# A change to a kernel

A Trainium2 kernel in raw Bass. Each change is traced through the code before it is run; then its result is given, and at the end why.

## The inputs

From the reference program:

~~~python
D_MODEL = 1024
BATCH = 1
SEQ = 2048
DEPTH = 2
GRID_W = 64
CTX_LEN = 256
N_MIXERS = 2
N_A = (DEPTH + 1) // 2
N_B = DEPTH // 2
N_HEADS = 8
NOPE_DIM = 128
ROPE_DIM = 64
V_DIM = 128
Q_LORA = 384
KV_LORA = 256
ATTN_W = N_HEADS * V_DIM
MLA_IN = Q_LORA + KV_LORA + ROPE_DIM + ATTN_W
ROPE_BASE = 10000.0
Q_BLOCK = 128
CONV_W = D_MODEL
CONV_K = 31
CONV_PAD = CONV_K // 2
EPS = 1e-6
kernel_name = "hybrid_mla_conformer_prefix_dit"
_drawn_inputs = setup_inputs
def setup_inputs(seed: int = 0) -> dict:
    key = jax.random.key(seed)
    ks = iter(jax.random.split(key, 32))
    f32 = jnp.float32
    def nrm(shape, scale):
        return jax.random.normal(next(ks), shape, f32) * scale
    d = D_MODEL
    return {
        "x": nrm((BATCH, SEQ, d), 1.0),
        "c": nrm((BATCH, d), 1.0),
        "ctx": nrm((BATCH, CTX_LEN, d), 1.0),
        "c_ctx": nrm((d,), 1.0),
        "w_mod": nrm((DEPTH, d, 3 * d), 0.3 * d ** -0.5),
        "b_mod": nrm((DEPTH, 3 * d), 0.01),
        "g_pre": 1.0 + nrm((DEPTH, d), 0.02),
        "g_post": 1.0 + nrm((DEPTH, d), 0.02),
        "mla_w_in": nrm((N_A, d, MLA_IN), d ** -0.5),
        "mla_g_q": 1.0 + nrm((N_A, Q_LORA), 0.02),
        "mla_w_uq": nrm((N_A, Q_LORA, N_HEADS * (NOPE_DIM + ROPE_DIM)), Q_LORA ** -0.5),
        "mla_g_kv": 1.0 + nrm((N_A, KV_LORA), 0.02),
        "mla_w_ukv": nrm((N_A, KV_LORA, N_HEADS * (NOPE_DIM + V_DIM)), KV_LORA ** -0.5),
        "mla_w_o": nrm((N_A, ATTN_W, d), ATTN_W ** -0.5),
        "cv_w_in": nrm((N_B, d, 3 * CONV_W), d ** -0.5),
        "cv_w_dw": nrm((N_B, CONV_K, 1, CONV_W), CONV_K ** -0.5),
        "cv_b_dw": nrm((N_B, CONV_W), 0.01),
        "cv_g_ln": 1.0 + nrm((N_B, CONV_W), 0.02),
        "cv_b_ln": nrm((N_B, CONV_W), 0.01),
        "cv_w_o": nrm((N_B, CONV_W, d), CONV_W ** -0.5),
    }
def setup_inputs(seed=0):
    import zlib
    import numpy as np
    out = dict(_drawn_inputs(seed))
    spreads = {}
    factors = {'ctx': 5.01,
     'c_ctx': 3.106,
     'b_mod': 3.262,
     'g_pre': 8.0,
     'g_post': 8.0,
     'mla_g_q': 8.0,
     'mla_g_kv': 8.0,
     'cv_b_dw': 46.778,
     'cv_g_ln': 35.909,
     'cv_b_ln': 64.0}
    for name, (base, spread) in spreads.items():
        noise = np.random.default_rng([zlib.crc32(name.encode()), seed]).standard_normal(out[name].shape)
        drawn = base * np.exp(spread * noise) if base else spread * noise
        out[name] = __import__('jax').numpy.asarray(drawn.astype(out[name].dtype))
    for name, factor in factors.items():
        out[name] = (out[name] * factor).astype(out[name].dtype)
    return out
~~~

## The kernel

This version passes the check below. Parts that the changes do not touch are left out, as marked.

~~~python
import itertools
from contextlib import ExitStack
import numpy as np
import concourse.bass as bass
from concourse import mybir
F32 = mybir.dt.float32
F32R = mybir.dt.float32r
ALU = mybir.AluOpType
ACT = mybir.ActivationFunctionType
AXX = mybir.AxisListType.X
P = 128
D = 1024
KD = D // P
SEQ, CTX = 2048, 256
TOK = SEQ + CTX
BLK = 512
NBLK = SEQ // BLK
HEADS, NOPE, ROPE, VDIM = 8, 128, 64, 128
QL, KVL = 384, 256
KQ, KKV = QL // P, KVL // P
CONV_K, PAD = 31, 15
PHASES = 8
CCH = P // PHASES
NCOL = SEQ // PHASES
# ... lines 25 to 28 left out
NKT = TOK // P
NCHUNK = 5
MOD_TILES = 2 * 3 * KD
MOD_FIRST = 2 * KD
# ... lines 33 to 64 left out
def placed(nc, name, shape, dtype, at):
    with ExitStack() as st:
        if at:
            st.enter_context(nc.sbuf_tensor("to_" + name, [P, at // 4], F32))
        return st.enter_context(nc.sbuf_tensor(name, shape, dtype))
def load_first(nc, net, sp, pieces):
    for x in pieces:
        if x < 2 * NCHUNK:
            dst, src, sem = ((net.kr_raw, net.kr, net.s_krin), (net.k_raw, net.kn[0], net.s_k1))[x // NCHUNK]
            sp.dma_start(dst[:, chunk(x % NCHUNK)], src[:, chunk(x % NCHUNK)]).then_inc(sem, 16)
# ... lines 75 to 79 left out
def first_high(nc, net, act, step):
    if step == 0:
        act.wait_ge(net.s_krin, 16 * NCHUNK)
        nc.scalar.activation(net.krhi[:], net.kr_raw[:], ACT.Copy).then_inc(net.s_krhi, 1)
    if step == 1:
        act.wait_ge(net.s_k1, 16 * NCHUNK)
        for c in range(NCHUNK):
            nc.scalar.activation(net.khi[:, chunk(c)], net.k_raw[:, chunk(c)], ACT.Copy).then_inc(net.s_khi, 1)
    if step == 2:
        act.wait_ge(net.s_q[0], 48)
        nc.scalar.activation(net.qhi[:, 0], net.qst[:, 0], ACT.Copy).then_inc(net.s_qhi, 1)
        nc.scalar.activation(net.qr_hl[:, 0], net.qrst[:, 0], ACT.Copy).then_inc(net.s_qhi, 1)
# ... lines 92 to 108 left out
def heads_high(nc, net, act, p):
    act.wait_ge(net.s_o[p % 2], 16 * (p // 2 + 1))
    nc.scalar.activation(net.o_hi[:, p % 2], net.o_raw[:, p % 2], ACT.Copy).then_inc(net.s_ohi, 1)
# ... lines 112 to 115 left out
def w_o0_high(nc, net, act, k):
    act.wait_ge(net.s_w0[k], 16)
    nc.scalar.activation(net.w0hi[:, k], net.w0raw[:, k], ACT.Copy).then_inc(net.s_w0hi, 1)
# ... lines 119 to 122 left out
def root_mean(nc, net, out, sums, n):
    return nc.scalar.activation(out, sums, ACT.Sqrt, scale=1.0 / n, bias=net.eps[:])
# ... lines 125 to 128 left out
def scale_rows(nc, net, l, streams):
    scale = 3 * KD * l + KD
    return nc.vector.scalar_tensor_tensor(
        out=net.amul[:, l, :, 0:streams], in0=net.mod[:, scale:scale + KD, 0:streams], scalar=1.0,
        in1=net.gpre[:, l].unsqueeze(2).to_broadcast([P, KD, streams]), op0=ALU.add, op1=ALU.mult)
RAWS, GATES, QS, KEYS, VALS = (tuple(f"{n}{i}" for i in range(k)) for n, k in (("R", 6), ("G", 8), ("U", 6), ("K", 2), ("V", 2)))
CHUNKS = RAWS + GATES + QS + KEYS + VALS
# ... lines 136 to 153 left out
def front(nc, net):
    R = BLK // P
    MR = 7
    hid = [(net.x, b * BLK, R, 0) for b in range(NBLK)] + [(net.ctx, 0, CTX // P, 1)]
# ... lines 158 to 162 left out
    def outputs(t, name):
# ... lines 164 to 176 left out
        return [("val", tt, i, BLK, c) for tiles, c in ((R, False), (CTX // P, True))[:1 + end] for tt in range(tiles)]
# ... lines 178 to 190 left out
    with nc.cleanup_on_exit(), ExitStack() as st:
# ... lines 192 to 199 left out
        xt = sb("x", [P, R, D])
        xc = xt.rearrange("p r n -> p (r n)").rearrange("p (k n) -> p k n", k=KD)
        xr, rsx = sb("x_rows", [P, D]), sb("x_roots", [P, BLK])
# ... lines 203 to 215 left out
        t2 = sb("t2", [P, BLK])
        rob = sb("rob", [P, 2, BLK])
        c_row = sb("c_row", [1, D])
        squared = [ob[:, 0:2], ob[:, 2:4], rs[:], rob[:]]
        msum = sb("msum", [P, MOD_FIRST, 2])
        sx, rx = sb("sx", [P, R]), sb("rx", [P, R])
        gq, gkv = sb("gq", [P, KQ]), sb("gkv", [P, KKV])
# ... lines 223 to 228 stand in the diff
        s_c, s_again = net.sems("fr_c_in", 2), net.sems("fr_mod_again", 2)
        (s_small, s_gains, s_csilu, s_mdot, s_mod, s_amul, s_add, s_whi, s_wlo, s_ss, s_rt, s_rx, s_slice, s_h,
         s_hhi, s_hlo, s_out, s_eva, s_evd, s_sq, s_ssum, s_sum, s_root, s_rinv, s_xn, s_xhi, s_xlo, s_cs, s_rob,
         s_rope, s_kr, s_krot, s_const, s_xr, s_rxst, s_rxin, s_xsq, s_xadd, s_xroot, s_xinv) = (net.sem("fr_" + n) for n in (
             "small", "gains", "csilu", "mod_dot", "mod", "amul", "add", "whi", "wlo", "ss", "rt", "rx", "slice",
             "h", "hhi", "hlo", "out", "eva", "evd", "sq", "ssum", "sum", "root", "rinv", "xn", "xhi", "xlo", "cs_in",
             "rob", "rope", "kr_stored", "kr_read", "const", "x_rows_in", "x_roots_stored", "x_roots_in",
# ... lines 236 to 242 stand in the diff
            return net.mod_raw[:, i] if i < KD else wmod1[:, i - KD] if i < KD + MR else wmod2[:, 0]
        def after(t, name, names):
            p = ORDERS[t].index(name) - 1
            return p >= 0 and ORDERS[t][p] in names
        def w_slot(g):
# ... lines 248 to 259 left out
        def _(sp):
            def load_x(b, k):
                src, n, w = cols[b]
                if b:
                    sp.wait_ge(s_h, (b - 1) * KD + k + 1)
                sp.dma_start(xc[:, k, 0:w], src[k, :, n:n + w]).then_inc(s_xc[k], 16)
            def load_rows(b, r):
                src, n, tiles, _ = hid[b]
                i = R * (b - 1) + r
                if i:
                    sp.wait_ge(s_ss, i)
                rows = src[n:n + tiles * P, :].rearrange("(p r) d -> r p d", r=tiles)
                sp.dma_start(xr[:], rows[r]).then_inc(s_xr, 16)
            def store_roots(b):
                tiles = hid[b][2]
                sp.wait_ge(s_rx, b)
                sp.dma_start(net.x_roots[b:b + 1, 0:tiles * P].rearrange("o (p r) -> p (o r)", r=tiles), rx[:, 0:tiles]
                             ).then_inc(s_rxst, 16)
            def load_roots(b):
                w = width(b)
                sp.wait_ge(s_rxst, 16 * b)
                sp.wait_ge(s_h, b * KD)
                sp.dma_start(rsx[:, 0:w], net.x_roots[b:b + 1, 0:w].to_broadcast([P, w])).then_inc(s_rxin, 16)
            def load_w(g):
                name = seq[g][1]
                n = width_of(name)
                src = net.w_first[g] if g < KD else net.w_front[CHUNKS.index(name if name[0] != "C" else "R" + name[1]), :, 0:n]
                sp.dma_start(w_slot(g)[:, 0:n], src).then_inc(s_w[g % 3], 16)
# ... lines 288 to 300 left out
            def stores(g):
                t, name = seq[g]
                cols = slice(t * BLK, (t + 1) * BLK)
                for o, (kind, i, e, w, ctx) in enumerate(outs[g], first_out[g]):
                    if kind in ("R", "C"):
# ... lines 306 to 317 left out
                    if kind == "val":
                        dst = net.v[(NKT - CTX // P if ctx else t * R) + i, :, e * BLK:(e + 1) * BLK]
                    else:
                        dst = {"G": net.gate0, "nope": net.qn, "key": net.kn}[kind][i, :, to]
                    sp.dma_start(dst, ob[:, b, 0:w]).then_inc(s_st[b], 16)
# ... lines 323 to 326 left out
            for g, (t, name) in enumerate(seq):
                if g + 3 < NG:
                    sp.wait_ge(s_wlo, g + 1)
                    load_w(g + 3)
                if g < 3:
                    load_mod(g + 5)
# ... lines 333 to 340 stand in the diff
                        load_mod_again(i)
                if g in dot_at and 0 < dot_at[g] < MOD_FIRST - 1:
                    load_mod_again(dot_at[g] + 1)
                at = STEPS[t]
                if name == at["rope_in"]:
                    if t:
# ... lines 347 to 385 left out
        @block.tensor
        def _(pe):
            def block_sum():
                pe.wait_ge(s_c[0], 16)
                for half in range(2):
                    mm = nc.tensor.matmul(ps[:, half], net.ones[0:1, :], c_row[:, half * BLK:(half + 1) * BLK], start=True,
# ... lines 392 to 407 stand in the diff
                pe.wait_ge(s_wlo, k + 1)
                if k < KD - 1:
                    for o in outputs:
                        nc.tensor.matmul(ps[:, o], w(wlo, o), h0hi[:, k], start=False, stop=False)
                    pe.wait_ge(s_hlo, k + 1)
                    for o in outputs:
                        mm = nc.tensor.matmul(ps[:, o], w(whi, o), h0lo[:, k], start=False, stop=False)
                    mm.then_inc(s_slice, 1)
                    return
                pe.wait_ge(s_hlo, k + 1)
                for o in outputs:
                    nc.tensor.matmul(ps[:, o], w(wlo, o), h0hi[:, k], start=False, stop=False)
                    nc.tensor.matmul(ps[:, o], w(whi, o), h0lo[:, k], start=False, stop=True).then_inc(s_out, 1)
            def column_sum(t, which):
# ... lines 422 to 428 left out
                if which == "c":
                    nc.tensor.matmul(SUM[:, n % 2, 0:w], net.ones[:], ssum[:, 0:w], start=True, stop=True).then_inc(s_sum, 1)
                    return
                nc.tensor.matmul(SUM[:, n % 2, 0:w], ones_r[:], sum_hi[:, 0:w], start=True, stop=False)
                nc.tensor.matmul(SUM[:, n % 2, 0:w], ones_r[:], sum_lo[:, 0:w], start=False, stop=True).then_inc(s_sum, 1)
            pe.wait_ge(s_const, 3)
            block_sum()
            for g, (t, name) in enumerate(seq):
# ... lines 437 to 443 left out
                for o, (kind, i, e, w, ctx) in enumerate(outs[g], first_out[g]):
# ... lines 445 to 448 left out
                    out = ps[:, o % 4, 0:w]
                    if kind in ("R", "G", "C"):
                        hb = 0 if ctx else hs
                        for k in range(KD):
                            if ctx and i == 3:
                                pe.wait_ge(s_hlo, NBLK * KD + k + 1)
                            if kind == "R" and i == 3:
                                pe.wait_ge(s_hlo, t * KD + k + 1)
                            c = slice(k * P, (k + 1) * P)
                            mm = split3(nc, out, whi[:, ws, c], wlo[:, ws, c], hhi[hb][:, k, 0:w], hlo[hb][:, k, 0:w],
                                        k == 0, k == KD - 1)
                    elif kind == "val":
                        n = slice(i * P, (i + 1) * P)
                        for k in range(KKV):
                            c = slice(k * BLK, (k + 1) * BLK)
                            a, b = (chi[:, k, n], clo[:, k, n]) if ctx else (xhi[:, KV0 + k, n], xlo[:, KV0 + k, n])
                            mm = split3(nc, out, a, b, whi[:, ws, c], wlo[:, ws, c], k == 0, k == KKV - 1)
                    else:
                        kc, x0 = (KKV, KV0) if kind == "key" else (KQ, 0)
                        for k in range(kc):
                            c = slice((e * kc + k) * P, (e * kc + k + 1) * P)
                            a, b = (chi[:, k], clo[:, k]) if ctx else (xhi[:, x0 + k], xlo[:, x0 + k])
                            mm = split3(nc, out, whi[:, ws, c], wlo[:, ws, c], a, b, k == 0, k == kc - 1)
                    mm.then_inc(s_out, 1)
# ... lines 473 to 479 left out
        def _(act):
            def block_squares(r):
                act.wait_ge(s_xc[r], 16)
                nc.scalar.activation(squared[r], xc[:, 2 * r:2 * r + 2], ACT.Square).then_inc(s_xsq, 1)
            def squares(b, r):
                i = R * (b - 1) + r
                act.wait_ge(s_xr, 16 * (i + 1))
                nc.scalar.activation(xr[:], xr[:], ACT.Square, accum_out=sx[:, r:r + 1]).then_inc(s_ss, 1)
            def root_x(b):
                tiles = hid[b][2]
                act.wait_ge(s_ss, R * (b - 1) + tiles)
                if b > 1:
                    act.wait_ge(s_rxst, 16 * (b - 1))
                root_mean(nc, net, rx[:, 0:tiles], sx[:, 0:tiles], D).then_inc(s_rt, 1)
            def w_high(g):
# ... lines 495 to 500 left out
                nc.scalar.activation(whi[:, g % 3, 0:n], w_slot(g)[:, 0:n], ACT.Copy).then_inc(s_whi, 1)
            def hidden_high(b, k):
                s, n, w = hid[b][3], b * KD + k, width(b)
                act.wait_ge(s_h, n + 1)
# ... lines 505 to 510 left out
            def square(t, which):
                x0, kc, w = parts(which)
                if which == "c":
                    act.wait_ge(s_eva, evicted[out_at(t, "C4")])
                    act.wait_ge(s_xlo, 5 * NBLK)
                    src = rawc[:, 0:KKV]
                else:
# ... lines 518 to 520 left out
                    src = raw[:, x0:x0 + kc]
                nc.scalar.activation(xn[:, x0:x0 + kc, 0:w], src, ACT.Square).then_inc(s_sq, 1)
            def root(t, which):
# ... lines 524 to 527 left out
                root_mean(nc, net, rs[:, n % 2, 0:w], SUM[:, n % 2, 0:w], kc * P).then_inc(s_root, 1)
            def latent_high(t, which):
                x0, kc, w = parts(which)
                d = done_parts(t, which)
                if t and which != "c":
                    act.wait_ge(s_out, first_out[start_of[t]])
                for k in range(kc):
                    act.wait_ge(s_xn, d + k + 1)
# ... lines 536 to 542 stand in the diff
            for r in range(KD // 2):
                block_squares(r)
            act.wait_ge(s_small, SMALL)
# ... lines 546 to 554 stand in the diff
                at = STEPS[t]
                if g + 2 < NG:
                    w_high(g + 2)
                if g < KD - 1:
                    hidden_high(0, g + 1)
                if name in at["rows"]:
                    squares(t + 1, at["rows"].index(name))
# ... lines 562 to 593 left out
                for o, (kind, i, e, w, ctx) in enumerate(outs[g], first_out[g]):
# ... lines 595 to 597 left out
                    if kind == "R":
# ... lines 599 to 602 left out
                        dst, func = raw[:, i], ACT.Copy
                    elif kind == "C":
                        dst, func = rawc[:, i - KQ], ACT.Copy
                    else:
# ... lines 607 to 609 left out
                        dst, func = ob[:, b % 4, 0:w], ACT.Silu if kind == "G" else ACT.Copy
                    nc.scalar.activation(dst, ps[:, o if o < KD else o % 4, 0:w], func).then_inc(s_eva, 1)
                    if t == 0 and (kind, i) == ("R", 4):
                        square(t, "kv")
                    if t == 0 and (kind, i) == ("R", 2):
# ... lines 615 to 619 left out
        def _(dve):
            def inverse(b):
                tiles = hid[b][2]
                dve.wait_ge(s_rt, b)
                nc.vector.reciprocal(rx[:, 0:tiles], rx[:, 0:tiles]).then_inc(s_rx, 1)
            def block_statistics():
                add = lambda out, x, y: nc.vector.tensor_tensor(out, x, y, ALU.add).then_inc(s_xadd, 1)
                total = squared[0]
                for r in (1, 2):
                    dve.wait_ge(s_xsq, r + 1)
                    if r == 2:
                        dve.wait_ge(s_xadd, 1)
                    add(total, total, squared[r])
                dve.wait_ge(s_xadd, 2)
                add(total[:, 0], total[:, 0], total[:, 1])
# ... lines 635 to 643 stand in the diff
                    dve.wait_ge(s_xc[k // 2], 16)
                else:
                    dve.wait_ge(s_xc[k], 16 * (b + (k < KD // 2)))
                if k == 0 and b:
                    dve.wait_ge(s_rxin, 16 * b)
                    if s:
# ... lines 650 to 659 stand in the diff
                nc.vector.scalar_tensor_tensor(out=hlo[b % 2][:, k, 0:w], in0=tmp[:, n % 2, 0:w], scalar=mod[:, k, s:s + 1],
                                               in1=hhi[b % 2][:, k, 0:w].bitcast(F32), op0=ALU.add,
                                               op1=ALU.subtract).then_inc(s_hlo, 1)
            def w_low(g):
                n = width_of(seq[g][1])
                dve.wait_ge(s_whi, g + 1)
# ... lines 666 to 686 left out
            def latent_inverse(t, which):
                n, (_, _, w) = norm_of(t, which), parts(which)
                dve.wait_ge(s_root, n + 1)
                nc.vector.reciprocal(rs[:, n % 2, 0:w], rs[:, n % 2, 0:w]).then_inc(s_rinv, 1)
            def latent_norm(t, which):
                n, (x0, kc, w) = norm_of(t, which), parts(which)
                dve.wait_ge(s_rinv, n + 1)
                gain = gq if which == "q" else gkv
                for k in range(kc):
                    src = rawc[:, k] if which == "c" else raw[:, x0 + k]
                    nc.vector.scalar_tensor_tensor(out=xn[:, x0 + k, 0:w], in0=src, scalar=gain[:, k:k + 1],
                                                   in1=rs[:, n % 2, 0:w], op0=ALU.mult, op1=ALU.mult).then_inc(s_xn, 1)
# ... lines 699 to 705 left out
            def rotate(u, src, read):
# ... lines 707 to 710 left out
                nc.vector.stream_shuffle(t2[:], src, SHUFFLE).then_inc(s_rob, 1)
                nc.vector.tensor_tensor(rob[:, u % 2], src, cs[:, 0], ALU.mult).then_inc(read, 1)
                dve.wait_ge(s_rob, 2 * u + 1)
                nc.vector.tensor_tensor(t2[:], t2[:], cs[:, 1], ALU.mult).then_inc(s_rob, 1)
                dve.wait_ge(s_rob, 2 * u + 2)
                nc.vector.tensor_tensor(rob[:, u % 2], rob[:, u % 2], t2[:], ALU.add).then_inc(s_rope, 1)
            def dot(i, s, w):
                nc.vector.scalar_tensor_tensor(out=w, in0=w, scalar=1.0, in1=cond[s][:, 0:D], op0=ALU.mult, op1=ALU.mult,
                                               accum_out=msum[:, i, s:s + 1]).then_inc(s_mdot, 1)
            def modulation(s, k, n):
                part = lambda a: a.rearrange("p (a k) -> p a k", a=2)[:, :, k]
                nc.vector.tensor_tensor(part(mod[:, 0:MOD_FIRST, s]), part(msum[:, :, s]), part(net.bm[:, 0:MOD_FIRST]),
                                        ALU.add).then_inc(s_mod, 1)
                dve.wait_ge(s_mod, n)
                nc.vector.scalar_tensor_tensor(out=amul[:, 0, k, s], in0=part(mod[:, 0:MOD_FIRST, s])[:, 1], scalar=1.0,
                                               in1=net.gpre[:, 0, k], op0=ALU.add, op1=ALU.mult).then_inc(s_amul, 1)
            nc.vector.memset(net.eps[:], EPS).then_inc(s_const, 1)
            nc.vector.memset(net.ones[:], 1.0).then_inc(s_const, 1)
            dve.wait_ge(s_const, 2)
            nc.vector.tensor_copy(ones_r[:], net.ones[:]).then_inc(s_const, 1)
            def first_modulation(k):
# ... lines 732 to 744 stand in the diff
            w_low(1)
            for g, (t, name) in enumerate(seq):
                at = STEPS[t]
                if g < KD - 1:
# ... lines 749 to 755 stand in the diff
                    hidden_low(0, g + 1)
                if name == at["x_root"]:
                    inverse(t + 1)
                if t == LAST - 1 and name == "U4":
                    inverse(t + 2)
# ... lines 761 to 799 left out
                for o, (kind, i, e, w, ctx) in enumerate(outs[g], first_out[g]):
                    if by_dve[o]:
                        dve.wait_ge(s_out, o + 1)
                        rotate(roped[o] + t + 1, ps[:, o % 4], s_evd)
# ... lines 804 to 811 left out
def attention(nc, net):
# ... lines 813 to 821 left out
    NT = SEQ // P
    RB = BLK // P
    WO_HIGH, WO_LOW, POOL_LOW = 7, 2, 2
    with nc.cleanup_on_exit(), ExitStack() as st:
# ... lines 826 to 830 left out
        ss, rr, sx, rx = (to(n, [P, NT], 90112 + 4 * NT * i) for i, n in enumerate(("ss", "rr", "sx", "rx")))
# ... lines 832 to 854 left out
        ps = st.enter_context(nc.psum_tensor("at_ps", [P, 8, BLK], F32))
        S, T, O = ps[:, 0:NCHUNK], ps[:, NCHUNK:NCHUNK + 2], ps[:, NCHUNK + 2]
        yo, To = ps[:, 0:6].rearrange("p (n h) c -> p n (h c)", h=2), ps[:, 6:8]
# ... lines 858 to 869 left out
        (s_v, s_vhi, s_vlo, s_qk, s_mx, s_nmax, s_exp, s_rl, s_tr, s_hi, s_lo, s_mm, s_gden, s_og, s_recip, s_rlst,
         s_den) = (net.sem("at_" + n) for n in (
             "v_in", "vhi", "vlo", "qk", "mx", "nmax", "exp", "rl", "tr", "hi", "lo", "mm", "gden", "og", "recip",
# ... lines 873 to 878 left out
        (s_gpd, s_y, s_ss, s_rt, s_rs, s_tmp, s_x1, s_sx, s_rtx, s_rx, s_xn, s_To, s_hid,
         s_Tl) = (net.sem("ao_" + n) for n in (
             "gp", "y", "ss", "rt", "rs", "tmp", "x1", "sx", "rtx", "rx", "xn", "T", "h",
# ... lines 882 to 923 left out
        def load_v(sp, h):
            if isinstance(h, int):
                src = net.v[:, :, h * VDIM:(h + 1) * VDIM]
            else:
                src = net.v[:, :, bass.ds(h * VDIM, VDIM)]
            sp.dma_start(vst[:], src.rearrange("t p d -> p t d")).then_inc(s_v, 16)
        def load_mod(sp, b, r):
            src = net.w_mod[bass.ds(b + MOD_FIRST, 1)] if not isinstance(b, int) else net.w_mod[
                MOD_FIRST + b:MOD_FIRST + b + 1]
            sp.dma_start(wmod[:, r], src.rearrange("a p k c -> p (a k) c")).then_inc(s_wmod[r], 16)
        def spread_reciprocals(sp, h, j):
# ... lines 935 to 940 left out
            sp.dma_start(den[:], net.rl_row[0:1, :].to_broadcast([P, BLK])).then_inc(s_den, 16)
        @block.sync
        def _(sp):
# ... lines 944 to 952 left out
            def phase(h, j, last):
# ... lines 954 to 986 left out
            for j in range(NBH):
                phase(0, j, False)
            with sp.Fori(0, (HEADS - 2) // 3) as turn:
                for h in (turn * 3 + 1, turn * 3 + 2, turn * 3 + 3):
                    for j in range(NBH):
                        phase(h, j, False)
            for j in range(NBH):
                phase(HEADS - 1, j, True)
# ... lines 995 to 1004 left out
            sp.dma_start(gpd[:], net.gp_flat[0:1, :].to_broadcast([P, D])).then_inc(s_gpd, 16)
# ... lines 1006 to 1031 left out
        def _(pe):
# ... lines 1033 to 1051 left out
            def transposes(h, j, n):
# ... lines 1053 to 1059 left out
                for i in range(QT):
                    mm = nc.tensor.transpose(T[:, n % 2, i * P:(i + 1) * P], prob[:, j % 2, i, n * P:(n + 1) * P],
                                             net.ident[:])
                mm.then_inc(s_tr, 1)
# ... lines 1064 to 1076 left out
            def modulation_tile(h, j):
# ... lines 1078 to 1086 left out
                nc.tensor.matmul(macc[:, col], wmod[:, r, 0], net.ones[:, 0:1], start=True,
                                 stop=True).then_inc(s_mused, 1)
            def phase(h, j, with_scores=True):
                nh, nj = (h, j + 1) if j + 1 < NBH else (h + 1, 0)
                for i in range(QT):
                    for c in range(NCHUNK):
# ... lines 1093 to 1096 left out
                        if c in PAIRS_AFTER[i]:
                            pair(h, j, first_pair[i] + PAIRS_AFTER[i].index(c))
                            if not with_scores and first_pair[i] + PAIRS_AFTER[i].index(c) == GPT_AFTER:
                                pe.wait_ge(s_gp, 2)
                                nc.tensor.transpose(S[0:2 * KD, 0, 0:P], gp[:], net.ident[:]).then_inc(s_gpT, 1)
# ... lines 1102 to 1114 left out
            for j in range(NBH):
                phase(0, j)
            with pe.Fori(0, (HEADS - 2) // 3) as turn:
                for h in (turn * 3 + 1, turn * 3 + 2, turn * 3 + 3):
                    for j in range(NBH):
                        phase(h, j)
            for j in range(NBH):
                phase(HEADS - 1, j, j + 1 < NBH)
            for n in (NKT - 2, NKT - 1):
                values(HEADS - 1, NBH - 1, n)
            def turn(t, k):
# ... lines 1126 to 1131 left out
                for r in range(width(t) // P):
                    mm = nc.tensor.transpose(To[:, n % 2, r * P:(r + 1) * P],
                                             xn[:, t % 2 * RB + r, k * P:(k + 1) * P], net.ident[:])
                mm.then_inc(s_To, 1)
            for n in range(NT):
# ... lines 1137 to 1147 left out
                for h in range(2):
                    c = slice(h * BLK, (h + 1) * BLK)
                    for k in range(KD):
                        if n == 0:
                            pe.wait_ge(s_wlo_first if k < POOL_LOW else s_wlo, k + 1 if k < POOL_LOW else k + 1 - POOL_LOW)
                            mm = nc.tensor.matmul(yo[:, n, c], ohi[:, p, k, tok], wlo[:, k, c], start=False,
                                                  stop=k == KD - 1)
                        else:
                            mm = split3(nc, yo[:, n % 3, c], ohi[:, p, k, tok], olo[:, p, k, tok],
                                        whi[:, k, c], wlo[:, k, c], k == 0, k == KD - 1)
                    if h == 1:
                        mm.then_inc(s_y, 1)
# ... lines 1160 to 1165 left out
            for half in range(2):
                for k in range(half * HK, (half + 1) * HK):
                    mm = nc.tensor.transpose(yo[:, 1, k * P:(k + 1) * P], xn[:, (NT - 1) % (2 * RB), k * P:(k + 1) * P],
                                             net.ident[:])
                mm.then_inc(s_Tl, 1)
        @block.scalar
        def _(act):
            def k_high(h, c):
# ... lines 1174 to 1176 left out
                nc.scalar.activation(khi[:, chunk(c)], kst[:, chunk(c)], ACT.Copy).then_inc(s_khi, 1)
            def v_high(h, c):
# ... lines 1179 to 1181 left out
                nc.scalar.activation(vhi[:, c * KPV:(c + 1) * KPV], vst[:, c * KPV:(c + 1) * KPV],
                                     ACT.Copy).then_inc(s_vhi, 1)
            def q_high(h, j):
# ... lines 1185 to 1189 left out
                nc.scalar.activation(qhi[:, r], qst[:, r], ACT.Copy).then_inc(s_qhi, 1)
                nc.scalar.activation(qr[:, r], qrst[:, r], ACT.Copy).then_inc(s_qhi, 1)
# ... lines 1192 to 1204 left out
            def high(h, j, n):
# ... lines 1206 to 1209 left out
                nc.scalar.activation(pthi[:, ring(j, n)], T[:, n % 2], ACT.Copy).then_inc(s_hi, 1)
# ... lines 1211 to 1221 left out
            def phase(h, j, last=False):
# ... lines 1223 to 1261 left out
            for j in range(NBH):
                phase(0, j)
            with act.Fori(0, (HEADS - 2) // 3) as turn:
                for h in (turn * 3 + 1, turn * 3 + 2, turn * 3 + 3):
                    for j in range(NBH):
                        phase(h, j)
            for j in range(NBH):
                phase(HEADS - 1, j, True)
            store_output(HEADS - 1, NBH - 1)
            def stat(n):
# ... lines 1272 to 1276 left out
                root_mean(nc, net, rr[:, n:n + 1], ss[:, n:n + 1], D).then_inc(s_rt, 1)
            def stat_x1(n):
                act.wait_ge(s_x1, n + 1)
                act.wait_ge(s_ss, n + 1)
                nc.scalar.activation(junk[:], x1b[:, n % 2], ACT.Square, accum_out=sx[:, n:n + 1]).then_inc(s_sx, 1)
                act.wait_ge(s_sx, n + 1)
                root_mean(nc, net, rx[:, n:n + 1], sx[:, n:n + 1], D).then_inc(s_rtx, 1)
# ... lines 1284 to 1313 left out
        def _(dve):
# ... lines 1315 to 1335 left out
            def negated(h, j, i):
# ... lines 1337 to 1342 left out
                nc.vector.tensor_scalar(nmax[:, i % 2:i % 2 + 1], mx[:, i % 2, 7:8], -SCALE, None,
                                        ALU.mult).then_inc(s_nmax, 1)
            def denominator(h, j, i):
# ... lines 1346 to 1350 left out
                nc.vector.reciprocal(rl[:, j % 2, i:i + 1], lsum[:, i % 2, 7:8]).then_inc(s_recip, 1)
            def gates_and_gains():
                dve.wait_ge(s_mused, MOD_LATER)
                nc.vector.tensor_tensor(net.mod[:, MOD_FIRST:MOD_TILES, 0], macc, net.bm[:, MOD_FIRST:MOD_TILES],
# ... lines 1355 to 1357 left out
                for l in range(2):
                    gate = 3 * KD * l + 2 * KD
                    nc.vector.tensor_tensor(gp[:, l * KD:(l + 1) * KD], net.mod[:, gate:gate + KD, 0], net.gpost[:, l],
                                            ALU.mult).then_inc(s_gp, 1)
# ... lines 1362 to 1371 left out
            def output(h, j):
# ... lines 1373 to 1377 left out
                nc.vector.tensor_tensor(og[:, j % 2], O[:], gden[:], ALU.mult).then_inc(s_og, 1)
            def phase(h, j, last=False):
# ... lines 1380 to 1424 left out
            for j in range(NBH):
                phase(0, j)
            with dve.Fori(0, (HEADS - 2) // 3) as turn:
                for h in (turn * 3 + 1, turn * 3 + 2, turn * 3 + 3):
                    for j in range(NBH):
                        phase(h, j)
# ... lines 1431 to 1433 left out
            def residual(n):
                dve.wait_ge(s_rt, n + 1)
                nc.vector.reciprocal(rr[:, n:n + 1], rr[:, n:n + 1]).then_inc(s_rs, 1)
                dve.wait_ge(s_rs, n + 1)
                nc.vector.scalar_tensor_tensor(out=ytmp[:], in0=yo[:, n % 3], scalar=rr[:, n:n + 1], in1=gpd[:],
                                               op0=ALU.mult, op1=ALU.mult).then_inc(s_tmp, 1)
# ... lines 1440 to 1444 left out
            def normalise(n):
                dve.wait_ge(s_rtx, n + 1)
                nc.vector.reciprocal(rx[:, n:n + 1], rx[:, n:n + 1]).then_inc(s_rx, 1)
# ... lines 1448 to 1450 left out
                nc.vector.tensor_scalar(xn[:, n % (2 * RB)], x1b[:, n % 2], rx[:, n:n + 1], None, ALU.mult).then_inc(s_xn, 1)
# ... lines 1452 to 1465 left out
        def _(pool):
            def gate(h, j):
# ... lines 1468 to 1472 left out
                nc.gpsimd.tensor_tensor(gden[:].rearrange("d (i p) -> d i p", i=QT), den[:].rearrange("d (p i) -> d i p", i=QT),
                                        gst[:, j % 2].rearrange("d (i p) -> d i p", i=QT), ALU.mult).then_inc(s_gden, 1)
# ... lines 1475 to 1484 left out
            def phase(h, j):
# ... lines 1486 to 1504 left out
def convolution(nc, net, hhi, hlo, z0, zs, qs):
# ... lines 1506 to 1515 left out
    with nc.cleanup_on_exit(), ExitStack() as st:
# ... lines 1517 to 1530 left out
        ow_raw, phase = net.w1raw, net.phase
# ... lines 1532 to 1551 left out
        ps = st.enter_context(nc.psum_tensor("ci_ps", [P, 8, BLK], F32))
# ... lines 1553 to 1562 left out
        s_h = net.sems("ci_h_in", 2 * (NBLK - 1))
# ... lines 1564 to 1580 left out
        B, A, G, C = range(4)
# ... lines 1582 to 1664 left out
        def _(sp):
            for b in range(NBLK - 1):
                for half in range(2):
                    k = slice(half * KD // 2, (half + 1) * KD // 2)
                    sp.dma_start(raw_h[:, home(b), k], net.h1[k, :, b * BLK:(b + 1) * BLK].rearrange("k p n -> p k n")
                                 ).then_inc(s_h[2 * b + half], 16)
                if b == 0:
                    for dst, src in ((bdw, net.b_dw), (tw, net.tap_w), (tb, net.tap_b)):
                        sp.dma_start(dst[:], src).then_inc(s_const, 16)
# ... lines 1674 to 1708 left out
            def store_turned(i, phase):
                n = i * PHASES + phase
                sp.wait_ge(s_turn, n + 1)
                sp.dma_start(net.z_phases[TAPPED[i], :, phase], zr[:, n % 2]).then_inc(s_acc[n % 2], 16)
# ... lines 1713 to 1724 left out
            def load_zg(b, k, which):
                dst, src, sem = ((z, net.z_phases, s_zin), (gt, net.gate1, s_gtin))[which]
                sp.dma_start(dst[b % 2][:, k], src[k, :, b].rearrange("g p n -> p g n")).then_inc(
                    s_last[which] if k.start == L else sem[b % 2], 16)
            def first_loads(q):
                if q == 1:
                    sp.wait_ge(s_wlo, 3 * GROUPS)
                    for dst, src in ((gln[:], net.g_ln), (bln[:], net.b_ln)):
                        sp.dma_start(dst, src).then_inc(s_oconst, 16)
# ... lines 1734 to 1799 left out
            sp.dma_start(gp[:], net.gp_flat[1:2, :].to_broadcast([P, D])).then_inc(s_gpin, 16)
# ... lines 1801 to 1816 left out
        def _(act):
            def w_high(g, s):
# ... lines 1819 to 1826 left out
                nc.scalar.activation(whi[:, slot(g, s)], wst[:, s], ACT.Copy).then_inc(s_whi, 1)
            def h_high(n):
                if n >= KD:
                    act.wait_ge(s_h[(n - KD) // 4], 16)
                nc.scalar.activation(h_tile(hhi, n), h_tile(raw_h, n), ACT.Copy).then_inc(s_hhi, 1)
            def sigmoid(x):
# ... lines 1833 to 1836 left out
                nc.scalar.activation(sig[:, n % 2], ps[:, number[x] % 6], ACT.Sigmoid).then_inc(s_sig, 1)
# ... lines 1838 to 1844 left out
            def high_parts(g, q):
# ... lines 1846 to 1849 left out
                nc.scalar.activation(uhi[:, q % 2, HALO:HALO + NCOL], raw[:, q % 4], ACT.Copy).then_inc(s_uhi, 1)
                act.wait_ge(s_band[n % 3], 16 * (n // 3 + 1))
                nc.scalar.activation(bhi[:, q % 2], band[:, n % 3], ACT.Copy).then_inc(s_bhi, 1)
# ... lines 1853 to 1860 left out
            def turn(i, phase):
# ... lines 1862 to 1865 left out
                if i and phase < 2:
                    act.wait_ge(s_d, at[TAPPED[i - 1], CH - 2 + phase] + 1)
                nc.scalar.activation(zr[:, n % 2], acc[:].rearrange("p (n s) -> p s n", s=PHASES)[:, phase],
                                     ACT.Copy).then_inc(s_turn, 1)
# ... lines 1870 to 1986 left out
        def _(dve):
# ... lines 1988 to 1990 left out
            def product(x):
                _, g, b = x
                m, n, src = place[x], pair(x), ps[:, number[x] % 6]
# ... lines 1994 to 2236 left out
        def _(pe):
            def product(x):
# ... lines 2239 to 2248 left out
                for k in range(KD):
# ... lines 2250 to 2252 left out
                    mm = split3(nc, ps[:, n % 6], whi[:, w, k * P:(k + 1) * P], wlo[:, w, k * P:(k + 1) * P],
# ... lines 2254 to 2260 left out
            def convolve(g, q):
# ... lines 2262 to 2266 left out
                for j in range(OFFS):
                    c = slice(j * P, (j + 1) * P)
                    mm = split3(nc, ps[:, 6 + q % 2, 0:NCOL], bhi[:, q % 2, c], blo[:, n % 3, c], uhi[:, q % 2, j:j + NCOL],
# ... lines 2270 to 2301 left out
            for u in range(TB):
                for k in range(KD):
                    pe.wait_ge(s_owlo, k + 1)
                    for h in range(2):
                        c = slice(h * BLK, (h + 1) * BLK)
                        mm = nc.tensor.matmul(yp[:, u, c], vhi[0][:, k, u * P:(u + 1) * P], owlo[:, k, c], start=False,
                                              stop=k == KD - 1)
                mm.then_inc(s_y, 1)
            for b in range(1, NB):
                for u in range(TB):
# ... lines 2312 to 2315 left out
                    for h in range(2):
                        c = slice(h * BLK, (h + 1) * BLK)
                        for k in range(KD):
# ... lines 2319 to 2322 left out
                            mm = split3(nc, yp[:, u, c], vhi[b % 2][:, k, tok], vlo[b % 2][:, k, tok],
# ... lines 2324 to 2329 left out
        net = Net(nc, stack)
        sb = lambda n, s, d=F32: stack.enter_context(nc.sbuf_tensor(n, s, d))
        scratch = lambda n, s: nc.dram_tensor(n, s, F32, kind="Internal").ap()
        net.x, net.ctx, net.c_cols, net.out = io["x"], io["ctx"], io["c_cols"], out
        net.w_first, net.x_first = io["w_first"], io["x_first"]
        net.x_cols, net.ctx_cols = io["x_cols"], io["ctx_cols"]
        net.w_mod, net.b_mod, net.g_pre, net.g_post = io["w_mod"], io["b_mod"], io["g_pre"], io["g_post"]
        net.c_rows, net.w_modr, net.w_front, net.g_q, net.g_kv = (
            io[n] for n in ("c_rows", "w_modr", "w_front", "g_q", "g_kv"))
        net.w_o0, net.cv_w_in, net.bands, net.b_dw = io["w_o0"], io["cv_w_in"], io["bands"], io["b_dw"]
        net.tap_w, net.tap_b = io["tap_w"], io["tap_b"]
        net.g_ln, net.b_ln, net.w_o1 = io["g_ln"], io["b_ln"], io["w_o1"]
        net.ident_in, net.phase_in, net.rope_tab = (io[n] for n in ("ident", "phase", "rope_tab"))
        net.x_roots = scratch("x_roots", [NBLK + 1, BLK])
        net.gate0 = scratch("silu_gate0", [HEADS, P, SEQ])
        net.qn = scratch("q_nope", [HEADS, P, SEQ])
        net.qr = scratch("q_rope", [HEADS // 2, P, SEQ])
        net.qr_heads = net.qr.rearrange("t (e p) n -> (t e) p n", e=2)
        net.kn = scratch("k_nope", [HEADS, P, TOK])
        net.kr = scratch("k_rope", [P, TOK])
        net.v = scratch("values", [NKT, P, HEADS * VDIM])
        net.og = scratch("attn_gated", [HEADS, P, SEQ])
        net.x1 = scratch("x1", [SEQ, D])
        net.h1 = scratch("h1", [KD, P, SEQ])
        net.u_phases = scratch("u_phases", [KD, P, PHASES, NCOL])
        net.u_rows = scratch("u_rows", [len(TAPPED), P, SEQ])
        net.u_chunks = net.u_phases.rearrange("g (q c) s n -> (g q) (c s) n", c=CCH)
        net.z_phases = scratch("z_phases", [KD, P, PHASES, NCOL])
        net.z_chunks = net.z_phases.rearrange("g (q c) s n -> (g q) (c s) n", c=CCH)
        net.gate1 = scratch("silu_gate1", [KD, P, PHASES, NCOL])
        net.rl_row = scratch("reciprocal_row", [1, BLK])
        net.gp_row = scratch("gate_rows", [2 * KD, P])
        net.gp_flat = net.gp_row.rearrange("(l k) p -> l (k p)", l=2)
        net.ident, net.ones = sb("ident", [P, P]), sb("ones", [P, P])
        net.eps = sb("eps", [P, 1])
        net.phase = sb("phase", [P, PHASES])
        net.s_wo1 = net.sems("w_o1_in", KD)
        net.s_cw = net.sems("cv_w_in", 3)
        net.s_w0, net.s_o = net.sems("w_o0_in", KD), net.sems("og_in", 2)
        net.s_w0hi, net.s_w0lo, net.s_ohi, net.s_olo = (net.sem(n) for n in ("w_o0_high", "w_o0_low", "og_high", "og_low"))
        net.s_st = net.sems("fr_stored", 4)
        net.s_q = net.sems("q_in", 2)
        net.s_k1, net.s_krin, net.s_krhi, net.s_kr, net.s_khi, net.s_klo, net.s_qhi, net.s_qlo = (net.sem(n) for n in (
            "first_k_in", "kr_in", "kr_high", "kr_low", "k_high", "k_low", "q_high", "q_low"))
        net.s_ogst, net.s_rowst = net.sems("og_stored", 2), net.sem("rows_stored")
        net.mod = sb("mod", [P, 6 * KD, 2])
        net.amul = sb("amul", [P, 2, KD, 2])
        net.cc = sb("c_silu", [P, KD, 2])
        net.bm = sb("b_mod", [P, MOD_TILES])
        net.gpre, net.gpost = sb("g_pre", [P, 2, KD]), sb("g_post", [P, 2, KD])
        held = NBLK * KD * BLK * 4
        net.w0hi, net.w0lo, net.w0raw = (placed(nc, n, [P, KD, D], d, at) for n, d, at in (
            ("w_o0_hi", F32R, 0), ("w_o0_lo", F32R, 92160), ("w_o0_raw", F32, 92160)))
        net.o_hi, net.o_lo, net.o_raw = (placed(nc, n, [P, 2, KD, NCOL], d, at) for n, d, at in (
            ("og_hi", F32R, 129024), ("og_lo", F32R, 145408), ("og_raw", F32, 145408)))
        net.khi, net.klo, net.krhi, net.krlo = (placed(nc, n, [P, TOK], F32R, FIRST_HOME + 4 * TOK * i)
                                                for i, n in enumerate(("at_khi", "at_klo", "at_krhi", "at_krlo")))
        net.mod_raw = placed(nc, "w_mod_raw", [P, KD, D], F32, 0)
        net.k_raw, net.kr_raw = (placed(nc, n, [P, TOK], F32, FIRST_HOME + 4 * TOK * i)
                                 for i, n in ((1, "k_raw"), (3, "kr_raw")))
        net.qst, net.qrst, net.qhi, net.qlo, net.qr_hl = (
            placed(nc, n, [P, 2, BLK], d, FIRST_HOME + 16 * TOK + 8 * BLK * i) for i, (n, d) in enumerate((
                ("at_qst", F32), ("at_qrst", F32), ("at_qhi", F32R), ("at_qlo", F32R), ("at_qr", F32R))))
        net.h1raw = placed(nc, "h1raw", [P, NBLK, KD, BLK], F32, 0)
        net.cw = placed(nc, "cv_w", [P, 3, D], F32, CW_HOME)
        net.w1raw = placed(nc, "w_o1_raw", [P, KD, D], F32, 0)
# ... lines 2396 to 2401 left out
def constants():
# ... lines 2403 to 2413 left out
    phase = (np.arange(P)[:, None] % PHASES == np.arange(PHASES)[None, :]).astype(np.float32)
# ... lines 2415 to 2477 left out
~~~

## The check

Each version is built for the chip and then run in the instruction-level simulator with its race detector on. The run must end, and the outputs must be finite and agree with the reference within bounds. A version can fail by a data race, a semaphore race, a deadlock, NaN or inf, wrong values, a read of memory that it has not written, or a refusal by the build. The simulator fills memory that was never written with NaN and refuses most reads of bytes that still belong to an earlier tile. The race detector takes semaphore waits and drains, with what follows from them, as order. Queue order serves between TensorE's matmuls and transposes, except in the row-tile case below; on another engine it does not order a compute instruction's write after an earlier compute instruction's read, whatever the distance. It also counts as data races, when nothing orders them, two engines on one PSUM bank and 32-partition quadrant, reads included; two matmuls from different row tiles of one tiling mode into one bank and quadrant; and two Pool instructions in which different Q7 cores both read or both write the same 16 partitions, the cores being counted from each operand's start partition. A wait on an engine's compute instruction covers its earlier compute instructions. Most reads of SBUF or PSUM bytes last written under another tensor's name are refused, padding included.

## Change 1, to the kernel above

~~~diff
--- before.py
+++ after.py
@@ -223,6 +223,7 @@
         wst2 = sb("w2", [P, D])
         ps = st.enter_context(nc.psum_tensor("fr_ps", [P, KD, BLK], F32))
         SUM = ps[:, 4:6]
+        spread_roots = ps[:, 2]
         s_xc = net.sems("fr_x_cols_in", KD)
         s_mw, s_w = net.sems("fr_mod_in", MOD_FIRST), net.sems("fr_w_in", 3)
         s_st, s_rst = net.s_st, net.sems("fr_rstored", 2)
@@ -236,7 +237,7 @@
              "x_squared", "x_added", "x_root", "x_inverse"))
         mod, amul, cc = net.mod, net.amul, net.cc
         block = st.enter_context(nc.Block())
-        SMALL = 3 * 16
+        SMALL = 4 * 16
         KV0 = KQ
         dot_at = {start_of[1] + 3 * i: i for i in range(MOD_FIRST)}
         def mod_weights(i):
@@ -333,8 +334,7 @@
                 if g == 3:
                     load_rows(1, 0)
                     sp.dma_start(cond[1][:], net.c_rows[1:2, :].to_broadcast([P, D])).then_inc(s_c[1], 16)
-                    for dst, src in ((net.gpost, net.g_post), (net.phase, net.phase_in), (gq, net.g_q), (gkv, net.g_kv),
-                                     (net.ident, net.ident_in)):
+                    for dst, src in ((net.gpost, net.g_post), (net.phase, net.phase_in), (gq, net.g_q), (gkv, net.g_kv)):
                         sp.dma_start(dst[:], src).then_inc(s_gains, 16)
                 if t == 0 and name == "G7":
                     for i in range(2):
@@ -392,16 +392,22 @@
                                           stop=True)
                 mm.then_inc(s_xroot, 1)
                 pe.wait_ge(s_xadd, 3)
-                nc.tensor.matmul(SUM[:, 0], net.ones[:], squared[0][:, 0], start=True, stop=False).then_inc(s_xroot, 1)
+                for j in range(R):
+                    nc.tensor.matmul(ps[:, R + j, 0:1], squared[0][:, 0, j * P:(j + 1) * P], net.ones[:, 0:1], start=True,
+                                     stop=False)
                 pe.wait_ge(s_xadd, 4)
-                nc.tensor.matmul(SUM[:, 0], net.ones[:], t2[:], start=False, stop=True).then_inc(s_xroot, 1)
+                for j in range(R):
+                    mm = nc.tensor.matmul(ps[:, R + j, 0:1], t2[:, j * P:(j + 1) * P], net.ones[:, 0:1], start=False, stop=True)
+                mm.then_inc(s_xroot, 1)
+                pe.wait_ge(s_xinv, 2)
+                nc.tensor.matmul(spread_roots, net.ones[:], t2[:], start=True, stop=True).then_inc(s_xroot, 1)
             def first_slice(k, ws):
                 w = lambda side, o: side[:, ws, o * P:(o + 1) * P]
                 outputs = range(len(FIRST))
                 pe.wait_ge(s_whi, k + 1)
                 pe.wait_ge(s_hhi, k + 1)
                 if k == 0:
-                    pe.wait_ge(s_xinv, 1)
+                    pe.wait_ge(s_xinv, 3)
                     pe.wait_ge(s_csilu, 1)
                 for o in outputs:
                     nc.tensor.matmul(ps[:, o], w(whi, o), h0hi[:, k], start=k == 0, stop=False)
@@ -536,7 +542,7 @@
                     dst = chi[:, k] if which == "c" else xhi[:, x0 + k]
                     nc.scalar.activation(dst, xn[:, x0 + k, 0:w], ACT.Copy).then_inc(s_xhi, 1)
             act.dma_start(c_row[:], net.c_rows[0:1, :]).then_inc(s_c[0], 16)
-            for dst, src in ((cc, net.c_cols), (net.bm, net.b_mod), (net.gpre, net.g_pre)):
+            for dst, src in ((cc, net.c_cols), (net.bm, net.b_mod), (net.gpre, net.g_pre), (net.ident, net.ident_in)):
                 act.dma_start(dst[:], src).then_inc(s_small, 16)
             act.wait_ge(s_xroot, 1)
             nc.scalar.activation(cond[0], ps[:, 0:2].rearrange("p a n -> p (a n)"), ACT.Silu).then_inc(s_csilu, 1)
@@ -546,9 +552,12 @@
             nc.scalar.activation(cc[:], cc[:], ACT.Silu).then_inc(s_csilu, 1)
             act.wait_ge(s_const, 2)
             nc.scalar.activation(sx[:, 0:1], net.eps[:], ACT.Sqrt).then_inc(s_const, 1)
-            act.wait_ge(s_xroot, 3)
-            root_mean(nc, net, rsx[:], SUM[:, 0], D).then_inc(s_xroot, 1)
+            act.wait_ge(s_const, 4)
+            act.wait_ge(s_xroot, 2)
+            root_mean(nc, net, sx[:], ps[:, R:2 * R, 0], D).then_inc(s_xroot, 1)
             w_high(0)
+            act.wait_ge(s_xroot, 4)
+            nc.scalar.activation(rsx[:], spread_roots, ACT.Copy).then_inc(s_xinv, 1)
             hidden_high(0, 0)
             w_high(1)
             for g, (t, name) in enumerate(seq):
@@ -635,9 +644,11 @@
                 dve.wait_ge(s_xsq, KD // 2)
                 add(t2[:], squared[3][:, 0], squared[3][:, 1])
             def block_inverse():
-                dve.wait_ge(s_xroot, 4)
-                nc.vector.reciprocal(rsx[:], rsx[:]).then_inc(s_xinv, 1)
+                dve.wait_ge(s_xroot, 3)
+                nc.vector.reciprocal(rx[:], sx[:]).then_inc(s_xinv, 1)
                 dve.wait_ge(s_xinv, 1)
+                nc.vector.tensor_tensor(t2.rearrange("p (j n) -> p j n", j=R), net.ident[:].unsqueeze(1).to_broadcast([P, R, P]),
+                                        rx[:].unsqueeze(2).to_broadcast([P, R, P]), ALU.mult).then_inc(s_xinv, 1)
             def scaled(b, k):
                 s, n, w = hid[b][3], b * KD + k, width(b)
                 if b == 0:
@@ -650,10 +661,14 @@
                         dve.wait_ge(s_amul, KD + 1)
                 if b == 0:
                     dve.wait_ge(s_amul, k + 1)
+                if n == 0:
+                    dve.wait_ge(s_xroot, 4)
+                if n == 1:
+                    dve.wait_ge(s_xinv, 3)
                 if n >= 2:
                     dve.wait_ge(s_hlo, n - 1)
                 nc.vector.scalar_tensor_tensor(out=tmp[:, n % 2, 0:w], in0=xc[:, k, 0:w], scalar=amul[:, 0, k, s:s + 1],
-                                               in1=rsx[:, 0:w], op0=ALU.mult, op1=ALU.mult).then_inc(s_h, 1)
+                                               in1=rsx[:, 0:w] if n else spread_roots, op0=ALU.mult, op1=ALU.mult).then_inc(s_h, 1)
             def hidden_low(b, k):
                 s, n, w = hid[b][3], b * KD + k, width(b)
                 dve.wait_ge(s_hhi, n + 1)
@@ -732,13 +747,14 @@
                 for i in (k, KD + k):
                     dve.wait_ge(s_mw[i], 16)
                     dot(i, 0, mod_weights(i))
+                if k == 0:
+                    block_inverse()
                 dve.wait_ge(s_mdot, 2 * k + 2)
                 modulation(0, slice(k, k + 1), k + 1)
             block_statistics()
             dve.wait_ge(s_csilu, 1)
             dve.wait_ge(s_small, SMALL)
             first_modulation(0)
-            block_inverse()
             scaled(0, 0)
             w_low(0)
             hidden_low(0, 0)
@@ -749,7 +765,7 @@
                     first_modulation(g + 1)
                     scaled(0, g + 1)
                 if g == KD:
-                    dve.wait_ge(s_gains, 80)
+                    dve.wait_ge(s_gains, 64)
                 if g + 2 < NG:
                     w_low(g + 2)
                 if g < KD - 1:
~~~

### Trace

1. The diff, in order.
 - Adds `spread_roots = ps[:, 2]` (PSUM bank 2).
 - `SMALL` goes from 48 to 64.
 - The `net.ident` load moves off the sync queue and leaves `s_gains`.
 - `block_sum` replaces two matmuls into `SUM[:, 0]` with eight into `ps[:, R + j, 0:1]` (banks 4 to 7), then adds a spread matmul into bank 2 after `s_xinv` 2. `first_slice` now waits `s_xinv` 3.
 - `act` loads `net.ident` on `s_small`.
 - `act` waits `s_const` 4 and `s_xroot` 2, writes `sx[:]`, and after `w_high(0)` copies `spread_roots` to `rsx`.
 - `block_inverse` now makes `rx` and a diagonal in `t2`.
 - `scaled` gains waits for n of 0 and 1, and reads `spread_roots` at n = 0.
 - `block_inverse` moves inside `first_modulation(0)`, and the `s_gains` wait becomes 64.

2. Load counts. `act` now issues four small loads (`cc`, `net.bm`, `net.gpre`, `net.ident`), each adding 16, so 64 equals `SMALL`. The sync loop has four gains loads, 64, equal to the new wait. DVE passes `dve.wait_ge(s_small, SMALL)` before `first_modulation(0)`, so `net.ident` is complete before the diagonal reads it.

3. Arithmetic. `squared[0][:, 0, j*P:(j+1)*P]` is a [128, 128] stationary operand and `ones[:, 0:1]` the moving one, so row m of `ps[:, 4 + j, 0]` holds the sum for token 128j + m. Each j has its own bank, and its start=True matmul precedes its start=False one, so no group clears another's bits. `root_mean` reads a [P, 4] pattern into `sx` [P, 4] with scale 1/1024; `rx` is its reciprocal. The diagonal puts `rx[m, j]` at t2[m, 128j + m] and zeros elsewhere. `ones.T @ t2` gives every partition `rx[m, j]` in column 128j + m: the former broadcast row of inverse roots. The values are right.

4. `s_xroot` by hand. PE's c-row matmul makes 1; its last sum matmul makes 2. ACT passes `act.wait_ge(s_xroot, 2)` and `root_mean` makes 3. DVE waits 3, then raises `s_xinv` to 1 and 2. PE waits `s_xinv` 2 and the spread matmul makes 4. The third and fourth increments cannot swap, since PE's needs `s_xinv` 2, which needs `s_xroot` 3. `s_xinv` 3 comes from the ACT copy after `s_xroot` 4. Can a wait here be met by another increment? No; the chain is total.

5. Does the chain deadlock? DVE finishes `block_statistics` (all four `s_xadd`) before `first_modulation(0)`, so PE's waits on 3 and 4 are met. `block_inverse` waits on ACT's root, whose own waits are for PE and `s_const` 4. That 4 is two memsets, the `ones_r` copy and ACT's own Sqrt, all issued beforehand. The chain ends.

6. Reused SBUF.
 - `sx[:, 0:1]` is written by the warm-up Sqrt; `act.wait_ge(s_const, 4)` covers it before `root_mean` writes `sx[:]`.
 - `t2`, read by PE's second sum, is overwritten by DVE only after `s_xroot` 3, which follows the 2 raised by PE's last sum matmul.
 - `rx` is written by DVE, then read after `dve.wait_ge(s_xinv, 1)`. Later ACT writes of `sx` and `rx` come after ACT passed `s_xroot` 4, hence after `s_xinv` 2.
 - `rsx` is written by ACT, and DVE's n = 1 use waits `s_xinv` 3.

7. Operand legality at n = 0. `scalar_tensor_tensor` has `xc` in SBUF and `spread_roots` in PSUM, with a pointer scalar in SBUF. The Trainium skill's PSUM page allows a VectorE instruction one tensor input from PSUM, so this is legal. The diagonal's inputs and output are SBUF tensors over all 128 partitions, so quadrants agree.

8. Bank 2 against later PE writes. `first_slice` at k = 0 writes `ps[:, o]` for each output, bank 2 presumably among them. Could that overtake a reader? The ACT copy raises `s_xinv` to 3, which PE awaits. The DVE read raises `s_h` to 1; `hidden_high(0, 0)` waits it and raises `s_hhi`, which PE awaits too. Both readers are before PE's write.

9. Bank 2, reader against reader. After `s_xroot` reaches 4, ACT runs `nc.scalar.activation(rsx[:], spread_roots, ACT.Copy).then_inc(s_xinv, 1)` behind `act.wait_ge(s_xroot, 4)`. DVE at n = 0 runs `scalar_tensor_tensor` with `in1=rsx[:, 0:w] if n else spread_roots` behind `dve.wait_ge(s_xroot, 4)`. Both read all 512 columns of bank 2 on all four quadrants. Does anything order the two?
 - Copy before DVE read: DVE would need `s_xinv` 3 or something later from ACT. Its waits before `scaled(0, 0)` are `s_mw`, `s_xroot` 3, `s_xinv` 1, `s_mdot` 2, `s_mod` 1, `s_xc[0]`, `s_amul` 1 and `s_xroot` 4. None is raised by the copy or anything after it; the `s_xinv` 3 wait is under `if n == 1`.
 - DVE read before copy: ACT would need `s_h` 1, and that wait is in `hidden_high(0, 0)`, issued after the copy. The `w_high(0)` ahead of the copy has left-out waits, but `s_h` 1 is not plausibly there, because that call only converts front weights.
 So the pair is unordered in both directions.

10. Is a read against a read a fault? The check counts two engines on one bank and quadrant as a data race, reads included. The Trainium skill's PSUM page also says ScalarE read against VectorE read on one bank and quadrant raised the collision error on every execute measured, with wrong data to the readers. The race is therefore real on the chip as well.

11. Remaining places. Bank 0 and 1 reads by ACT's Silu run beside PE writes to banks 4 to 7, so no bank is shared. ACT's `root_mean` over banks 4 to 7 has no other user until `first_slice`, which is behind `s_xinv` 3. The `s_c` and `s_gains` users keep their counts.

12. Forecast. Values, counts and SBUF order hold up. The one fault is the pair of reads of bank 2 released by the same `s_xroot` 4 on ScalarE and VectorE, with no wait between them. It lacks order on every schedule, early in the front phase, and should be reported as a PSUM bank conflict.

Verdict before the run: it fails with a data race (chance of passing: 4 in 100).

### Result

The version failed with a data race.

~~~text
PsumBankConflict: PSUM bank conflict (core 0): Activation READ(fr_ps) and the earlier DVE READ(fr_ps) both use PSUM bank 2, partitions 0-31, and nothing orders them: the earlier instruction is DVE instruction #14 and engine Activation is only synchronized with DVE instructions through #11.
Prior Instruction I-4591 : DVE TensorScalarPtr wait:S[fr_x_root]>=4 out=[dt.float32@fr_tmp_set:[[1024, 128], [1, 512]]] in=[dt.float32@fr_x_set:[[4096, 128], [1, 512]], dt.float32@amul_set:[[32, 128], [1, 1]], dt.float32@fr_ps_set+1024:[[4096, 128], [1, 512]]] op0=AluOpType.mult reverse0=False op1=AluOpType.mult reverse1=False apply_transpose=False is_tensor_scalar_addr=False is_scalar_tensor_tensor=True is_tensor_tensor_scan=False negate_second_output=False  update:S[fr_h]++1
Current Instruction I-3539 : ACT Activation wait:S[fr_x_root]>=4 out=[dt.float32@fr_x_roots_set:[[512, 128], [1, 512]]] in=[dt.float32@fr_ps_set+1024:[[4096, 128], [1, 512]], 0, 1, 0] func=ActivationFunctionType.Copy  update:S[fr_x_inverse]++1
~~~

## Trying a fix

Step 9 found this. DVE #14 is the n = 0 `scaled` read of `spread_roots`; #11 is the diagonal, the last DVE work behind `s_xroot` 4. The copy can follow the read; waiting on `s_h` 1 there keeps DVE's direct PSUM read first.

~~~diff
--- before.py
+++ after.py
@@ -558,4 +558,5 @@
             w_high(0)
             act.wait_ge(s_xroot, 4)
+            act.wait_ge(s_h, 1)
             nc.scalar.activation(rsx[:], spread_roots, ACT.Copy).then_inc(s_xinv, 1)
             hidden_high(0, 0)
~~~

The copy now starts only after DVE's read has completed, so bank 2 has one reader at a time. The next `s_h` increment needs `s_xinv` 3, hence the copy, so no other increment can meet the wait. DVE reaches `s_h` 1 without the copy, and `hidden_high(0, 0)` already waits for the same count, so a new deadlock is unlikely. What remains is a fault in left-out lines that the conflict hid. Chance of passing: 90 in 100.

The patched version passed the check.

The run confirms that the added wait orders the pair and exposes no second fault; it was a simulator run, not one on a chip. This cures the fault and keeps DVE's direct read of `spread_roots`, giving up the overlap of the two reads, which bank 2 cannot allow, and any order in which the copy comes first. Making DVE wait for `s_xinv` 3 at `n == 0` would also order them, but the direct read would then come after the copy into `rsx`, and DVE could as well read `rsx`.

## Why change 1 failed

Two engines may not use one PSUM bank and quadrant unordered, reads included. The rule stands in the check and on the Trainium skill's PSUM page, where colliding readers mostly got wrong data, so an overlap here could raise the collision error and give wrong data on a chip (this kernel was not run on one). Before the change no such pair existed: `scaled` took `in1` only from `rsx`, which is in SBUF.

The trace in hindsight. The forecast was right, and step 9 decided it, with step 10 supplying the rule. One list is incomplete: step 9 says "Its waits before `scaled(0, 0)` are `s_mw`, `s_xroot` 3, ..." but DVE also waits on `s_csilu` 1 and `s_small` 64 (and on `s_const` 2, `s_xsq` and `s_xadd` earlier). The ACT-side increments among these come before the copy, so the finding stands. Step 11's "The `s_c` and `s_gains` users keep their counts" is false for `s_gains`: its wait goes from 80 to 64, as steps 1 and 2 say, and 64 matches the four loads left.

Step 9 rested on a guess about the left-out waits in `w_high(0)`. The message settles it: ACT was synchronized with DVE only through #11. Step 8's "bank 2 presumably among them" rests on the unprinted length of `FIRST`. Its order holds either way, and the patched version keeps the waits that it names.

To carry over. When a change lets a second engine read a PSUM bank and quadrant that another engine also reads, check that a semaphore wait or a drain, or what follows from one, orders the two reads: one shared producer wait releases both together, and read against read still collides.
